# A change to a kernel

A Trainium2 kernel in raw Bass. Each change is traced through the code before it is run; then its result is given, and at the end why.

## The inputs

From the reference program:

~~~python
D_MODEL = 1024
BATCH = 1
SEQ = 512
DEPTH = 1
FOX_HEADS = 4
FOX_HEAD_DIM = D_MODEL // 16
RET_HEADS = 4
RET_HEAD_DIM = D_MODEL // 16
GDN_HEADS = 4
GDN_HEAD_DIM = D_MODEL // 8
FOX_WIDTH = FOX_HEADS * FOX_HEAD_DIM
RET_WIDTH = RET_HEADS * RET_HEAD_DIM
GDN_WIDTH = GDN_HEADS * GDN_HEAD_DIM
D_MIX = FOX_WIDTH + RET_WIDTH + GDN_WIDTH
Q_BLOCK = 128
RET_CHUNK = 128
GDN_CHUNK = 64
CONV_WIDTH = 4
RET_ANGLE_BASE = 10000.0
N_GROUPS = 4
EXPERTS_PER_GROUP = 8
TOP_K_EXPERTS = 2
EXPERT_FF = D_MODEL // 4
NORM_EPS = 1e-6
IN_SPLITS = (FOX_WIDTH, FOX_WIDTH, FOX_WIDTH, FOX_HEADS,
             RET_WIDTH, RET_WIDTH, RET_WIDTH, RET_WIDTH,
             GDN_WIDTH, GDN_WIDTH, GDN_WIDTH, GDN_WIDTH, GDN_HEADS, GDN_HEADS)
D_IN = sum(IN_SPLITS)
kernel_name = "hybrid_fox_retnet_gdn_hmoe"
F32 = jnp.float32
~~~

The reference program's inputs, by name, type and shape:

~~~text
x: float32 [1, 512, 1024]
norm1_w: float32 [1, 1024]
w_in: float32 [1, 1024, 3852]
fox_forget_bias: float32 [1, 4]
gdn_conv_w: float32 [1, 4, 1536]
gdn_a_log: float32 [1, 4]
gdn_dt_bias: float32 [1, 4]
gdn_norm_w: float32 [1, 128]
w_out: float32 [1, 1024, 1024]
norm2_w: float32 [1, 1024]
router_group_w: float32 [1, 1024, 4]
router_group_b: float32 [1, 4]
router_expert_w: float32 [1, 1024, 32]
router_expert_b: float32 [1, 4, 8]
expert_w1: float32 [1, 4, 8, 1024, 256]
expert_w3: float32 [1, 4, 8, 1024, 256]
expert_w2: float32 [1, 4, 8, 256, 1024]
final_norm_w: float32 [1024]
~~~

## The kernel

This version passes the check below. Parts that the changes do not touch are left out, as marked.

~~~python
from contextlib import ExitStack
import math
import numpy as np
import concourse.bass as bass
from concourse import mybir
F32 = mybir.dt.float32
F32R = mybir.dt.float32r
BF16 = mybir.dt.bfloat16
I32 = mybir.dt.int32
U32 = mybir.dt.uint32
ACT = mybir.ActivationFunctionType
ALU = mybir.AluOpType
AX_X = mybir.AxisListType.X
P = 128
D = 1024
S = 512
T = S // P
KC = D // P
HK = KC // 2
# ... lines 20 to 29 left out
TURNED = [u // 2 % 2 for u in range(PAIRS)]
HALVES = [(u + PAIRS, u) if TURNED[u] else (u, u + PAIRS) for u in range(PAIRS)]
# ... lines 32 to 37 stand in the diff
WMAX = 260
GROUPS = [("n", "zb", GZ + 260, 260), ("n", "fv", FV, 260),
# ... lines 40 to 43 left out
GIDX = {g[1]: i for i, g in enumerate(GROUPS)}
NIN = len(GROUPS)
GR_IN = 2 * NIN
OUTB = [(0, 512), (512, 256), (768, 256)]
NOUT = len(OUTB)
QUARTERS = [(0, 1), (4, 5), (6, 7), (2, 3)]
GRANULES = [(i // 2, i % 2, 2, tuple(range(i % 2 * HK, i % 2 * HK + HK)), GROUPS[i // 2][2], GROUPS[i // 2][3], GROUPS[i // 2][0])
# ... lines 51 to 55 left out
for _g, (_n, _i, _parts, _, _, _, _kind) in enumerate(GRANULES):
    _at += _i < _parts - 1
    PART_DONE[_g] = _at if _i < _parts - 1 else ("y", _n, (2 if _n == NIN else T - 1) if _kind == "n" else 1)
# ... lines 59 to 65 stand in the diff
AFTER[14].append(("ss", 0))
AFTER[15] += [("ssT", 0), ("dec", 0), ("dec", 1)]
AFTER[16] += [("ss", 1), ("kt", 0), ("kt", 1), ("ssT", 1), ("kt", 2), ("ktv", 0), ("ktv", 1), ("ktv", 2), ("decx", 0)]
# ... lines 69 to 88 left out
RT = {3: 0, 6: 1}
MT = [4, 5, 6, 7, 2, 3]
# ... lines 91 to 103 stand in the diff
            elif task[0] in ("ss", "ssT"):
                b.append(task)
            elif task[0] == "kt":
# ... lines 107 to 111 left out
            elif task[0] == "lv":
                _, pr, lv = task
# ... lines 114 to 149 left out
BANK = {}
# ... lines 151 to 156 left out
        BANK[_name] = (_base + _b, _uses[_b])
# ... lines 158 to 163 left out
CONST = {}
# ... lines 165 to 170 left out
NCONST = _at
RING = 4096
NSTAY = CONST["tri"][0]
def constant_table():
# ... lines 175 to 179 left out
    row, col = r[:, None], r[None, :]
# ... lines 181 to 210 left out
    put("desc", np.tile(NE - np.arange(NE), (P, 1)))
    put("gdesc", np.tile(NG - np.arange(NG), (P, 1)))
# ... lines 213 to 219 stand in the diff
    C0 = 1056
    R1 = 29 * KB
    R2 = R1 + 32 * KB
    RM = R2 + 29 * KB
    R7 = RM + 16 * KB
    R8 = R7 + 12 * KB
    R9 = R8 + 12 * KB
    R5 = R9 + 20 * KB
    R4 = R5 + 8 * KB
    R3 = R4 + 20 * KB
    with ExitStack() as ctx:
        def at(name, shape, offset, dt=F32):
            return nc.alloc_sbuf_tensor_at(name, shape, dt, offset=BASE + offset)
        def sem(name):
            return ctx.enter_context(nc.semaphore(name))
        arena = ctx.enter_context(nc.sbuf_tensor("arena", [P, (229344 - BASE) // 4 - 16], F32))
        CT = at("CT", [P, NCONST], C0)
# ... lines 237 to 240 left out
        tri, ident, strict = const("tri"), const("ident"), const("strict")
# ... lines 242 to 248 left out
        q0 = 64
        assert C0 + NCONST * 4 <= R1
        PDT = at("PDT", [P, 4], q0 + 32)
        PAE = at("PAE", [P, 8], q0 + 64)
# ... lines 253 to 261 stand in the diff
        late = (GR - 1) % 3, (GR - 1) % 2
        raw = [at(f"raw{i}", [P, HK, WMAX], R2 + (0 if i == late[0] else 3 + (i - late[0]) % 3) * gsz) for i in range(3)]
        whi = [at(f"whi{i}", [P, HK, WMAX], R2 + (1 if i == late[1] else 3) * gsz, F32R) for i in range(2)]
# ... lines 265 to 274 left out
        X0 = at("X0", [P, T, D], RM)
# ... lines 276 to 280 left out
        osq = at("osq", [P, T, 256], R7 + 4 * KB)
        fqT = at("fqT", [P, 2, S], R8)
# ... lines 283 to 292 stand in the diff
        sst = nrm[0]
        rtmp = [at(f"rtmp{i}", [P, T, NH, 32], R9 + (8 + 2 * i) * KB) for i in range(4)]
        FX = [R9 + (8 + 2 * i) * KB for i in range(6)] + [R1 + (20 + 2 * i) * KB for i in range(6)]
# ... lines 296 to 298 left out
        small = at("small", [P, 1024], R9 + 16 * KB)
# ... lines 300 to 324 left out
        ssx, rx = keep[:, 0:4], keep[:, 4:8]
# ... lines 326 to 335 left out
        cum = sml(336, 48)
        _, egc, tl, etl, bgc, sp8 = sml(384, 16), sml(400, 16), sml(416, 16), sml(432, 16), sml(448, 16), sml(464, 32)
# ... lines 338 to 353 stand in the diff
        cum_done = sem("cum_done"); rows_done = sem("rows_done"); cexp_done = sem("cexp_done")
        vb_done = sem("vb_done"); s_bw = sem("s_bw"); s_cB = sem("s_cB"); s_gB = [sem(f"s_gB{t}") for t in range(T)]; xe_done = sem("xe_done")
        sq_done = sem("sq_done"); root_done = sem("root_done"); ss_read = sem("ss_read"); kt_done = sem("kt_done")
        d_raw = sem("d_raw"); d_exp = sem("d_exp"); og_done = sem("og_done"); or_done = sem("or_done"); ds_ready = sem("ds_ready")
        di_ready = sem("di_ready"); qg_ready = sem("qg_ready")
        uinit = sem("uinit")
        y_copied = sem("y_copied")
        rot_done = sem("rot_done")
        sx_ready = sem("sx_ready"); pe_ready = sem("pe_ready"); pf_ready = sem("pf_ready"); foxh_done = sem("foxh_done"); gsq_read = sem("gsq_read"); scores_read = sem("scores_read")
        zg_done = sem("zg_done"); sqr_done = sem("sqr_done"); ssr_done = sem("ssr_done"); rtr_done = sem("rtr_done")
        mixr_done = sem("mixr_done"); mixg_done = sem("mixg_done"); rk_done = sem("rk_done"); silu2_done = sem("silu2_done"); s_x2 = sem("s_x2in")
        s_out = sem("s_out")
        def psum(name):
            return pb[BANK[name][0]]
# ... lines 368 to 374 left out
        def raw_of(g):
            return part(raw[g % 3] if g < LATE else raw_late[g % 3], g)
        def high_of(g):
            return part(whi[g % 2] if g < TIGHT else whi_tight[g % 2], g)
        def low_of(g):
            if g % 2:
                return part(wlo[1] if g < TIGHT else wlo_tight, g)
            return part(wlo[0] if g < LATE else wlo_late, g)
# ... lines 383 to 387 left out
        def wait_full(e, name):
            b, n = BANK[name]
            e.wait_ge(full[b], n + 1)
        def wait_read(e, name):
            b, n = BANK[name]
            e.wait_ge(free[b], n + 1)
        def release(ins, name):
            return ins.then_inc(free[BANK[name][0]], 1)
        tcol = {"v0": 8, "v1": 10, "k0": 4, "k1": 6, "q0": 0, "q1": 2}
        CONVN = {"v0": 0, "v1": 2, "k0": 4, "k1": 6, "q0": 8, "q1": 10}
# ... lines 398 to 412 left out
        xT = at("xT", [P, KC, P], 173 * KB)
# ... lines 414 to 435 left out
        zt = at("zt", [P, D], R3 + 32 * KB)
# ... lines 437 to 439 left out
        gm, gmx, gsum, gp, _, _, mm1, e2, den, gate0, gate1, ss2, r2, ssf, rf = (r1(i) for i in range(15))
# ... lines 441 to 449 left out
        h2d = nc.dram_tensor("h2d", [S, D], F32, kind="Internal")
        yd = nc.dram_tensor("yd", [2 * S, D], F32, kind="Internal")
# ... lines 452 to 458 stand in the diff
        w1_full = [sem(f"w1_full{i}") for i in range(4)]
        w3_full = [sem(f"w3_full{i}") for i in range(4)]
        w2_full = [sem(f"w2_full{i}") for i in range(3)]
        sel_ready = sem("sel_ready"); idx_full = sem("idx_full"); idx_ready = sem("idx_ready"); gathered = [sem(f"gathered{i}") for i in range(3)]
        xt_full = sem("xt_full"); xt_ready = sem("xt_ready"); up_full = sem("up_full"); gate_full = sem("gate_full"); sa_ready = sem("sa_ready"); loop_self = sem("loop_self"); next_rank = sem("next_rank"); pool_step = sem("pool_step")
        hid_ready = sem("hid_ready"); ht_full = sem("ht_full"); ht_ready = sem("ht_ready")
        oyA = sem("oyA"); oyB = sem("oyB"); scattered = [sem(f"scattered{i}") for i in range(2)]; s_fn = sem("s_fn")
        s_y = [sem(f"s_y{t}") for t in range(T)]
        s_zero = sem("s_zero"); zero_set = sem("zero_set"); gw_ready = sem("gw_ready"); tok_ready = sem("tok_ready"); rows_half = sem("rows_half"); first_half = sem("first_half"); w3_half = sem("w3_half"); fn_full = sem("fn_full"); w1_half = sem("w1_half")
        selt_full = sem("selt_full"); last_full = sem("last_full"); yy_done = sem("yy_done")
        FNB = (1, 2)
        LAST = [(0, 3), (4, 7), (5, 6), (0, 3)]
        acc_done = sem("acc_done")
        ssf_done = sem("ssf_done"); fin_done = sem("fin_done")
        def third(p, u):
            return p * (6 if u % 3 == 0 else 5) + u // 3
        def passes(e, unit, start):
# ... lines 476 to 478 left out
            with e.Fori(0, n) as p:
                for u in range(PAIRS):
                    unit(p, u)
                e.sem_inc(pass_done, 1)
# ... lines 483 to 487 left out
        block = ctx.enter_context(nc.Block())
        @block.sync
# ... lines 490 to 512 stand in the diff
                             (PRB[:, 0:NG], rgb[0:1, :].broadcast_to([P, NG])),
                             (PRB[:, NG:], reb.rearrange("a g e -> a (g e)").broadcast_to([P, NE])),
                             (PGN[:, :], gnw[0:1, :].broadcast_to([P, P]))):
                sp.dma_start(dst, src).then_inc(s_par, 16)
# ... lines 517 to 528 left out
            sp.wait_ge(zero_set, 1)
# ... lines 530 to 578 left out
            for n in range(NOUT):
# ... lines 580 to 585 left out
                cs = slice(OUTB[n][0], sum(OUTB[n]))
# ... lines 587 to 603 left out
            with sp.Fori(0, n) as p:
                for u in range(PAIRS - 3):
                    U = p * PAIRS + u
# ... lines 607 to 634 left out
            for t in range(T):
                for i in range(2):
                    sp.wait_ge(fin_done, 2 * t + i + 1)
                    cs = slice(i * 512, (i + 1) * 512)
                    sp.dma_start(outv[t][:, cs], yt[t][:, 1, cs]).then_inc(s_out, 16)
            sp.wait_ge(s_out, 32 * T)
        @block.tensor
        def _(pe):
            order = {0: list(ORDER_A), 1: list(ORDER_B)}
            def begin(name):
                b, n = BANK[name]
                assert order[b // 4].pop(0) == name, name
                if n:
                    pe.wait_ge(free[b], n)
                return pb[b]
            def end(ins, name):
# ... lines 651 to 656 stand in the diff
                    name = ("y", n, b)
# ... lines 658 to 666 stand in the diff
                            o = ps[:, 0:w]
                            terms = ((hHi[:, kc, tk], hi[:, c, :]), (hHi[:, kc, tk], lo[:, c, :]),
                                     (hLo[:, kc, tk], hi[:, c, :]))
                        else:
                            ch = slice(b * P, (b + 1) * P)
                            o = ps[:, :]
                            terms = ((hi[:, c, ch], hHi[:, kc, :]), (hi[:, c, ch], hLo[:, kc, :]),
                                     (lo[:, c, ch], hHi[:, kc, :]))
                        for i, (l, r) in enumerate(terms):
                            m = pe.matmul(o, l, r, start=(at == 0 and c == 0 and i == 0),
                                          stop=(at == parts - 1 and kc == chunks[-1] and i == 2), skip_group_check=True)
                    if at == parts - 1:
                        end(m, name)
                    if at < parts - 1 and b == (tiles[-1] if kind == "n" else 1):
# ... lines 681 to 686 stand in the diff
                    o = ps[:, h * P:(h + 1) * P]
                    m = f(h, o)
                end(m, name)
            def blocks(name, f, parts=(UP, DN)):
# ... lines 691 to 693 left out
                        m = f(h, r, ps[r, h * HB:(h + 1) * HB])
                end(m, name)
# ... lines 696 to 702 stand in the diff
                elif k[0] == "gcum":
# ... lines 704 to 724 left out
                elif k[0] == "prep":
                    t = k[1]
                    tk = slice(t * P, (t + 1) * P)
# ... lines 728 to 735 left out
                elif k[0] == "lv":
                    _, pr, lv = k
# ... lines 738 to 756 left out
                elif k[0] == "fin":
                    for i in range(2):
                        t = 2 * k[1] + i
                        wait_read(pe, ("Up", t, LEVELS - 1))
# ... lines 761 to 790 stand in the diff
                    w = (t + 1) * P
                    two = [begin(("fS", k, i)) for i in range(2)]
# ... lines 793 to 826 left out
                if k in RO:
# ... lines 828 to 830 left out
                    for j in range(T):
                        for i in range(2):
                            wait_read(pe, ("rS", 2 * pr + i, j))
                        for i in range(2):
                            h = 2 * pr + i
                            m = pe.matmul(ps[i * HD:(i + 1) * HD, j * P:S], rv[:, j, h * HD:(h + 1) * HD],
                                          retP[i][:, POFF[j]:POFF[j] + PW[j]], start=(j == 0), stop=(j == T - 1),
                                          skip_group_check=True)
# ... lines 839 to 891 left out
            def logits(n, i):
# ... lines 893 to 897 left out
                for t in range(T):
                    m = pe.matmul(ps[:, t * (NG + NE):(t + 1) * (NG + NE)], x2T[:, c, t * P:(t + 1) * P],
                                  rw[:, c, :], start=(c == 0 and t == 0), stop=(c == KC - 1),
                                  skip_group_check=True)
# ... lines 902 to 957 left out
            def columns(rows, q, at, a, b):
                for t in range(T):
                    m = pe.matmul(pb[0][:, at + a:at + b], rows[:, t, :, :], TG[:, t, q:q + 1, a:b], start=(t == 0), stop=(t == T - 1),
                                  skip_group_check=True)
# ... lines 962 to 989 left out
            def norm_rows(chunks):
                for c in chunks:
                    m = pe.matmul(pb[FNB[c // HK]][:, (c % HK) * P:(c % HK + 1) * P],
                                  ident[0:KC, c:c + 1].broadcast_to([KC, P]), fnr[:, :], start=True, stop=True,
                                  skip_group_check=True)
# ... lines 995 to 1066 left out
        def weight_high(e, g):
            e.wait_ge(raw_full[g % 3], 16 * (g // 3 + 1))
            if g >= 2:
                used = PART_DONE[g - 2]
                if isinstance(used, int):
                    e.wait_ge(half_used, used)
                else:
                    wait_full(e, used)
            e.activation(high_of(g), raw_of(g), ACT.Copy).then_inc(whi_done, 1)
        @block.scalar
        def _(act):
            cnt = [0]
            def link(ins):
# ... lines 1080 to 1112 stand in the diff
                    for t in range(T):
# ... lines 1114 to 1120 stand in the diff
                        elif what == "zb":
                            cp(mix[:, t, GW + 260:D], ps[:, 0:252])
# ... lines 1123 to 1127 left out
                        else:
                            i = cp({"rq": rq, "rk": rk, "rv": rv}[what][:, t, :], ps[:, 0:256])
# ... lines 1130 to 1155 stand in the diff
                            if h >= 2:
                                act.wait_ge(vb_done, h - 1)
                        else:
                            dst = (kT if what[0] == "k" else qT)[:, h, :]
                        act.activation(dst, cacc[i % 2][:, :], ACT.Silu).then_inc(silu_done, 1)
                        if b == 0 and what != "q1":
                            weight_high(act, 2 * n + 4)
                        if what[0] != "v":
                            act.wait_ge(silu_done, i + 1)
                            act.activation(nrm[i - 4][:, :], dst, ACT.Square).then_inc(sq_done, 1)
            def task(k):
# ... lines 1167 to 1193 left out
                elif k[0] == "silu":
                    act.wait_ge(z_in, 3)
                    act.activation(mix[:, :, 256:D], mix[:, :, 256:D], ACT.Silu).then_inc(silu2_done, 1)
# ... lines 1197 to 1214 left out
                for t in (t0, t0 + 1):
                    act.activation(gB[t], gB[t], ACT.Exp).then_inc(xe_done, 1)
# ... lines 1217 to 1223 stand in the diff
                    if k == ("fin", 0):
                        decay_rows(2)
# ... lines 1226 to 1233 left out
            for k in range(KSTEPS):
                if k < NFOX:
                    pr, t = FOX[k]
                    w = (t + 1) * P
                    for i in range(2):
# ... lines 1239 to 1242 left out
                        act.activation(Pf[k % 2][i][:, 0:w], Sx[k % 2][i][:, 0:w], ACT.Exp, scale=HD ** -0.5,
                                       bias=nmx[:, u:u + 1], accum_out=rs[:, u:u + 1]).then_inc(pe_ready, 1)
# ... lines 1245 to 1288 left out
            def squares_and_columns(n):
                for t in range(T):
                    wait_read(act, ("y", NIN + n, t))
                    for j in range(OUTB[n][0] // 256, sum(OUTB[n]) // 256):
                        link(act.activation(sqj[:, :], x2[:, t, j * 256:(j + 1) * 256], ACT.Square,
                                            accum_out=ssp[:, 4 * t + j:4 * t + j + 1]))
# ... lines 1295 to 1318 left out
            def turned(U):
# ... lines 1320 to 1324 left out
            def unit(p, u):
# ... lines 1326 to 1334 left out
                act.activation(hidT[:, :, :], pb[4][:, 0:2 * P].rearrange("p (c n) -> p c n", n=P), ACT.Copy).then_inc(ht_ready, 1)
# ... lines 1336 to 1339 left out
            for t in range(T):
                act.wait_ge(acc_done, t + 1)
                act.activation(jk[:, :], yt[t][:, 0, :], ACT.Square, accum_out=ssf[:, t:t + 1]).then_inc(ssf_done, 1)
                act.wait_ge(ssf_done, 2 * t + 1)
                act.activation(ssf[:, t:t + 1], ssf[:, t:t + 1], ACT.Sqrt, scale=1.0 / D, bias=eps).then_inc(ssf_done, 1)
        @block.gpsimd
        def _(pool):
            cnt = [0]
            def link(ins):
                cnt[0] += 1
                ins.then_inc(pool_self, 1)
                pool.wait_ge(pool_self, cnt[0])
            def weight_low(g):
                pool.wait_ge(whi_done, g + 1)
# ... lines 1354 to 1360 stand in the diff
                    t = k[1]
                    i = t % 2
                    tk = slice(t * P, (t + 1) * P)
                    wait_full(pool, ("QK", t))
                    pool.wait_ge(xe_done, t + 1)
                    pool.tensor_tensor(two(qT[:, :, tk]), two(qT[:, :, tk]), gB[t], ALU.mult).then_inc(qg_ready, 1)
# ... lines 1367 to 1378 left out
            def rotary(r, n):
                pool.wait_ge(y_copied, n + 1)
# ... lines 1381 to 1463 left out
            for t in range(T):
                pool.wait_ge(s_y[t], 16)
                pool.tensor_tensor(yt[t][:, 0, :], yt[t][:, 0, :], yt[t][:, 1, :], ALU.add).then_inc(yy_done, 1)
        @block.vector
        def _(dve):
            cnt = [0]
            def link(ins):
                cnt[0] += 1
                ins.then_inc(dve_self, 1)
# ... lines 1473 to 1533 stand in the diff
                dve.wait_ge(s_par, 16 * 6)
                dtv = PDT[:, :].unsqueeze(1).broadcast_to([P, T, 4])
# ... lines 1536 to 1559 left out
                link(dve.tensor_tensor(lfc[:, 8:12], lfc[:, 4:8], lf[:, 4:8], ALU.add))
                dve.tensor_tensor(lfc[:, 12:16], lfc[:, 8:12], lf[:, 8:12], ALU.add).then_inc(gates_done, 1)
# ... lines 1562 to 1567 stand in the diff
                    wait_full(dve, k)
                    dve.tensor_copy(cum, psum(k)[:, 0:48]).then_inc(cum_done, 1)
# ... lines 1570 to 1573 left out
                    dve.wait_ge(free[BANK[k][0]], BANK[k][1] + 1)
                    dve.sem_inc(cum_done, 1)
                    dve.wait_ge(cexp_done, 1)
                    link(dve.tensor_tensor(bgc, beta, egc, ALU.mult))
                elif k[0] == "vt":
# ... lines 1579 to 1583 left out
                    dve.wait_ge(free[BANK[k][0]], BANK[k][1] + 1)
                    dve.sem_inc(vb_done, 1)
# ... lines 1586 to 1649 left out
                elif k[0] == "lv":
                    _, pr, lv = k
# ... lines 1652 to 1680 left out
            for k in range(KSTEPS):
                if k == min(WS):
                    state_sum(WS[k])
                if k < NFOX:
                    pr, t = FOX[k]
                    w = (t + 1) * P
                    for i in range(2):
# ... lines 1688 to 1695 left out
                        j = dve.tensor_tensor_reduce(out=Sx[k % 2][i][:, 0:w], in0=psum(name)[:, 0:w], in1=cB8[:, 2 * pr + i, 0:w],
                                                     scale=1.0, scalar=-3.0e38, op0=ALU.add, op1=ALU.max,
# ... lines 1698 to 1904 left out
            def turned(U):
# ... lines 1906 to 1912 left out
            def unit(p, u):
# ... lines 1914 to 1933 left out
                for i, done in enumerate((oyA, oyB)):
                    cs = slice(i * 512, (i + 1) * 512)
# ... lines 1936 to 1964 left out
            def finish(t):
                dve.wait_ge(ssf_done, 2 * t + 2)
                dve.reciprocal(rf[:, t:t + 1], ssf[:, t:t + 1]).then_inc(rf_done, 1)
                dve.wait_ge(rf_done, t + 1)
                for i, b in enumerate(FNB):
                    cs = slice(i * 512, (i + 1) * 512)
                    dve.scalar_tensor_tensor(out=yt[t][:, 1, cs], in0=yt[t][:, 0, cs], scalar=rf[:, t:t + 1], in1=pb[b][:, :],
                                             op0=ALU.mult, op1=ALU.mult).then_inc(fin_done, 1)
            for t in range(T):
                dve.wait_ge(yy_done, t + 1)
                dve.wait_ge(last_full, t + 1)
                for i, b in enumerate(LAST[t]):
                    cs = slice(i * 512, (i + 1) * 512)
                    j = dve.tensor_tensor(yt[t][:, 0, cs], pb[b][:, :], yt[t][:, 0, cs], ALU.add)
                j.then_inc(acc_done, 1)
# ... lines 1980 to 1986 stand in the diff
def kernel(**inputs):
    import numpy as _np
# ... lines 1989 to 1991 left out
    nc = _bacc.Bacc("TRN2", target_bir_lowering=False, num_devices=1, dynamic_dma_scratch_size=RING)
# ... lines 1993 to 2000 stand in the diff
            a = a.reshape(NE, P, 2 * D)[_np.array(HALVES)].transpose(0, 2, 1, 3).reshape(PAIRS, P, 4 * D)
        a = _np.ascontiguousarray(a)
        arrays[f"in_{name}_dram"] = a
        args.append(nc.dram_tensor(f"in_{name}_dram", a.shape, _mybir.dt.from_np(a.dtype), kind="ExternalInput").ap())
    for i, (shape, dtype) in enumerate(_OUTS):
        dt = _mybir.dt.from_np(_np.dtype(dtype))
        args.append(nc.dram_tensor(f"out_{i}_dram", shape, dt, kind="ExternalOutput").ap())
# ... lines 2008 to 2010 left out
~~~

## The check

Each version is built for the chip and then run in the instruction-level simulator with its race detector on. The run must end, and the outputs must be finite and agree with the reference within bounds. A version can fail by a data race, a semaphore race, a deadlock, NaN or inf, wrong values, a read of memory that it has not written, or a refusal by the build. The simulator fills memory that was never written with NaN and refuses most reads of bytes that still belong to an earlier tile. The race detector takes semaphore waits and drains, with what follows from them, as order. Queue order serves between TensorE's matmuls and transposes, except in the row-tile case below; on another engine it does not order a compute instruction's write after an earlier compute instruction's read, whatever the distance. It also counts as data races, when nothing orders them, two engines on one PSUM bank and 32-partition quadrant, reads included; two matmuls from different row tiles of one tiling mode into one bank and quadrant; and two Pool instructions in which different Q7 cores both read or both write the same 16 partitions, the cores being counted from each operand's start partition. A wait on an engine's compute instruction covers its earlier compute instructions. Most reads of SBUF or PSUM bytes last written under another tensor's name are refused, padding included.

## Change 1, to the kernel above

~~~diff
--- before.py
+++ after.py
@@ -32,6 +32,7 @@
 NEG = -1e30
 LEVELS = 6
 HB = P // 2
+WARM = 36
 FQ, FK, FV, FFG = 0, 256, 512, 768
 RQ, RK, RV, RG = 772, 1028, 1284, 1540
 GQ, GK, GV, GZ, GA, GB = 1796, 2308, 2820, 3332, 3844, 3848
@@ -59,7 +60,7 @@
 AFTER = {g: [] for g in range(GR_IN)}
 for _i in range(NIN):
     AFTER[2 * _i + 1].append(("evac", _i))
-AFTER[3].append(("gates",))
+AFTER[3] += [("gates",), ("rb",)]
 AFTER[5].append(("gcum",))
 AFTER[7][:0] = [("vt", 0), ("vt", 1)]
 AFTER[9][:0] = [("vt", 2), ("vt", 3)]
@@ -91,13 +92,13 @@
 PW = [S - j * P for j in range(T)]
 POFF = [sum(PW[:j]) for j in range(T)]
 def tensor_orders():
-    a, b = [("par",), ("nb", 0), ("nb", 1)], [("xT", t, i) for t in range(T) for i in range(2)]
+    a, b = [], []
     for g in range(GR_IN):
         if g % 2 == 0:
             kind = GROUPS[g // 2][0]
             a += [("y", g // 2, n) for n in range(T if kind == "n" else 2)]
         for task in AFTER[g]:
-            if task[0] == "vt":
+            if task[0] in ("rb", "vt"):
                 b.append(task)
             elif task[0] == "gcum":
                 b.append(task)
@@ -213,7 +214,7 @@
     put("eps", np.full((P, 1), EPS))
     put("eps128", np.full((P, 1), EPS * P))
     return c
-def build(nc, consts, x, n1w, w_in, foxb, convw, alog, dtb, gnw, w_out, n2w, rgw, rgb, rew, reb,
+def build(nc, consts, x, turned, lead, w_in, foxb, alog, dtb, gnw, w_out, n2w, rgw, rgb, rew, reb,
           ew1, ew3, ew2, fnw, out):
     KB = 1024
     BASE = RING + 128
@@ -253,9 +254,13 @@
         PAL, epsm = PAE[:, 0:4], PAE[:, 4:5]
         PFB = at("PFB", [P, 4], q0 + 96)
         PRB = at("PRB", [P, NG + NE], q0 + 128)
-        PCW = at("PCW", [P, 4, 12], q0 + 288)
         PGN = at("PGN", [P, P], q0 + 480)
         assert q0 + 480 + 512 <= C0
+        RB = at("RB", [P, S], 16 * KB)
+        yr = [at(f"yr{i}", [P, S], (18 + 2 * i) * KB) for i in range(2)]
+        lead_in = at("lead_in", [P, KC + 4 * 12], 22 * KB)
+        n1p, PCW = lead_in[:, 0:KC], lead_in[:, KC:].rearrange("p (k b) -> p k b", k=4)
+        assert C0 + NCONST * 4 <= 16 * KB
         hHi = at("hHi", [P, KC, S], R1, F32R)
         hLo = at("hLo", [P, KC, S], R1 + 16 * KB, F32R)
         gsz = HK * WMAX * 4
@@ -283,10 +288,9 @@
         fkT = at("fkT", [P, 2, S], R8 + 4 * KB)
         fv = at("fv", [P, T, 256], R8 + 8 * KB)
         cB8 = at("cB8", [P, NH, S], R9)
-        n1r = at("n1r", [1, D], R9 + 12 * KB)
-        PW48 = at("PW48", [4 * 12, P], R9)
         rqs = at("rqs", [P, 16], q0 - 64)
         junk = at("junk", [P, D], R9 + 8 * KB)
+        xt0 = at("xt0", [P, KC, S], R3 + 16 * KB)
         cacc = [at(f"cacc{i}", [P, S], R9 + (8 + 2 * i) * KB) for i in range(2)]
         vS = [at(f"vS{i}", [P, S], R9 + (12 + 2 * i) * KB) for i in range(2)]
         nrm = [at(f"nrm{i}", [P, S], (R4 if i < 4 else R5) + 2 * (i % 4) * KB) for i in range(8)]
@@ -338,16 +342,15 @@
         sp8 = sp8.rearrange("p (t n) -> p t n", t=T)
         lf, lfc = sml(496, 16), sml(608, 16)
         rowsG, rowsF = small[0:16, 640:768], small[0:16, 768:896]
-        onesr = small[0:1, 640:768]
         ssk, ssq, rks, br, bgr, etr = (sml(512 + 16 * i, 16) for i in range(6))
         pb = [ctx.enter_context(nc.psum_tensor(f"bank{i}", [P, 512], F32)) for i in range(8)]
         full = [sem(f"full{i}") for i in range(8)]
         free = [sem(f"free{i}") for i in range(8)]
-        s_const = sem("s_const"); s_const2 = sem("s_const2"); s_n1 = sem("s_n1"); s_cw = sem("s_cw"); s_par = sem("s_par")
+        s_const = sem("s_const"); s_lead = sem("s_lead"); s_xt = [sem(f"s_xt{i}") for i in range(3)]; s_par = sem("s_par")
         s_x = [sem(f"s_x{t}") for t in range(T)]
         raw_full = [sem(f"raw_full{i}") for i in range(3)]
         whi_done = sem("whi_done"); wlo_done = sem("wlo_done"); half_used = sem("half_used")
-        ssx_done = sem("ssx_done"); xn_done = sem("xn_done"); hhi_done = sem("hhi_done")
+        ssx_done = sem("ssx_done"); first_low = sem("first_low"); xlo_done = sem("xlo_done"); conv_step = sem("conv_step"); hhi_done = sem("hhi_done")
         act_self = sem("act_self"); dve_self = sem("dve_self"); pool_self = sem("pool_self")
         tap0_done = sem("tap0_done"); silu_done = sem("silu_done")
         z_in = sem("z_in"); gexp_in = sem("gexp_in"); gexp_done = sem("gexp_done"); gates_done = sem("gates_done")
@@ -452,7 +455,7 @@
         w1v, w3v = (e.rearrange("q p (a n) -> q p a n", a=2) for e in (ew1, ew3))
         outv = out[0].rearrange("(t p) d -> t p d", p=P)
         s_rw = sem("s_rw"); ss2_done = sem("ss2_done"); s_h2d = sem("s_h2d")
-        rf_done = sem("rf_done"); one_set = sem("one_set"); pass_done = sem("pass_done"); rw_ready = sem("rw_ready"); lg_used = sem("lg_used"); ssp_done = sem("ssp_done"); ssp_sum = sem("ssp_sum"); r2_done = sem("r2_done")
+        rf_done = sem("rf_done"); one_set = sem("one_set"); pass_done = sem("pass_done"); rw_ready = sem("rw_ready"); ssp_done = sem("ssp_done"); ssp_sum = sem("ssp_sum"); r2_done = sem("r2_done")
         rexp_in = sem("rexp_in"); rexp_done = sem("rexp_done")
         m_done = sem("m_done"); route_done = sem("route_done")
         slots_freed = sem("slots_freed")
@@ -490,23 +493,32 @@
         def _(sp):
             def tokens(t):
                 sp.dma_start(X0[:, t, :], x[0, t * P:(t + 1) * P, :]).then_inc(s_x[t], 16)
-            tokens(0)
-            tokens(1)
-            sp.dma_start(CT[:, 0:NSTAY], consts[:, 0:NSTAY]).then_inc(s_const, 16)
+            def turned_tokens(i):
+                sp.dma_start(xt0[:, 2 * i:2 * i + 2, :].rearrange("p c n -> p (c n)"),
+                             turned[:, 2 * i * S:(2 * i + 2) * S]).then_inc(s_xt[min(i, 2)], 16)
             def granule(g):
                 if g >= 3:
                     sp.wait_ge(wlo_done, g - 2)
+                if g == 3:
+                    sp.wait_ge(first_low, 1)
                 _, _, _, chunks, c0, w, _ = GRANULES[g]
                 src = w_in[0] if g < GR_IN else w_out[0]
                 sp.dma_start(raw_of(g),
                              src[chunks[0] * P:(chunks[-1] + 1) * P, c0:c0 + w].rearrange("(c p) n -> p c n", p=P)
                              ).then_inc(raw_full[g % 3], 16)
             granule(0)
-            for t in range(2, T):
-                tokens(t)
-            for g in (1, 2):
-                granule(g)
-            sp.dma_start(CT[:, NSTAY:], consts[:, NSTAY:]).then_inc(s_const2, 16)
+            turned_tokens(0)
+            turned_tokens(1)
+            granule(1)
+            turned_tokens(2)
+            turned_tokens(3)
+            tokens(0)
+            tokens(1)
+            granule(2)
+            tokens(2)
+            tokens(3)
+            sp.dma_start(CT[:, 0:NSTAY], consts[:, 0:NSTAY]).then_inc(s_const, 16)
+            sp.dma_start(CT[:, NSTAY:], consts[:, NSTAY:]).then_inc(s_const, 16)
             for dst, src in ((PDT[:, :], dtb[0:1, :].broadcast_to([P, 4])),
                              (PAL[:, :], alog[0:1, :].broadcast_to([P, 4])),
                              (PFB[:, :], foxb[0:1, :].broadcast_to([P, 4])),
@@ -651,6 +663,8 @@
                 ins.then_inc(full[BANK[name][0]], 1)
             def granule(g, ready=None, between=None, tiles=range(T)):
                 pe.wait_ge(wlo_done, g + 1)
+                if g == 1:
+                    pe.wait_ge(xlo_done, KC)
                 n, at, parts, chunks, _, w, kind = GRANULES[g]
                 hi, lo = high_of(g), low_of(g)
                 for b in tiles if kind == "n" else range(2):
@@ -658,9 +672,6 @@
                     if ready is not None:
                         ready(b)
                     ps = begin(name) if at == 0 else psum(name)
-                    if g == 0:
-                        wait_read(pe, ("xT", b, 0))
-                        wait_read(pe, ("xT", b, 1))
                     for c, kc in enumerate(chunks):
                         if kind == "n":
                             tk = slice(b * P, (b + 1) * P)
@@ -681,6 +692,21 @@
                         m.then_inc(half_used, 1)
                     if between is not None:
                         between(b)
+            def first_granule():
+                n, _, _, chunks, _, w, _ = GRANULES[0]
+                hi, lo = high_of(0), low_of(0)
+                tiles = [begin(("y", n, b)) for b in range(T)]
+                pe.wait_ge(first_low, 1)
+                for c, kc in enumerate(chunks):
+                    pe.wait_ge(xlo_done, kc + 1)
+                    if c == HK // 2:
+                        pe.wait_ge(wlo_done, 1)
+                    for b in range(T):
+                        tk = slice(b * P, (b + 1) * P)
+                        for i, (l, r) in enumerate(((hHi[:, kc, tk], hi[:, c, :]), (hHi[:, kc, tk], lo[:, c, :]),
+                                                    (hLo[:, kc, tk], hi[:, c, :]))):
+                            m = pe.matmul(tiles[b][:, 0:w], l, r, start=(c == 0 and i == 0), stop=False, skip_group_check=True)
+                m.then_inc(half_used, 1)
             def four(name, f):
                 ps = begin(name)
                 for h in range(NH):
@@ -696,7 +722,11 @@
             def mm(o, l, r):
                 return pe.matmul(o, l, r, start=True, stop=True)
             def task(k):
-                if k[0] == "vt":
+                if k[0] == "rb":
+                    pe.wait_ge(s_const, 32)
+                    pe.wait_ge(ssx_done, 3)
+                    four(k, lambda t, o: mm(o, rx[:, t:t + 1].broadcast_to([P, P]), ident))
+                elif k[0] == "vt":
                     h = k[1]
                     pe.wait_ge(silu_done, h + 1)
                     four(k, lambda t, o: pe.transpose(o, vS[h % 2][:, t * P:(t + 1) * P], ident))
@@ -761,30 +791,25 @@
                         pe.wait_ge(kt_done, NH)
                         four(("wT", t), lambda h, o: mm(o, kbg[:, t, h, :], Um[i][:, h, :]))
                         four(("u0", t), lambda h, o: mm(o, Um[i][:, h, :], vb[:, t, h, :]))
-            par = begin(("par",))
-            pe.wait_ge(one_set, 1)
-            pe.wait_ge(s_n1, 16)
-            for i in range(2):
-                name = ("nb", i)
-                end(pe.matmul(begin(name)[:, :], onesr, n1r[:, i * 512:(i + 1) * 512], start=True, stop=True), name)
-            pe.wait_ge(s_const, 16)
-            pe.wait_ge(s_cw, 16)
-            end(pe.transpose(par[:, 0:48], PW48[:, :], ident[0:48, 0:48]), ("par",))
-            def turn_tokens(t):
-                for i in range(2):
-                    pe.wait_ge(xn_done, 2 * t + i + 1)
-                    four(("xT", t, i), lambda c, o: pe.transpose(o, X0[:, t, (4 * i + c) * P:(4 * i + c + 1) * P], ident))
-            turn_tokens(0)
-            turn_tokens(1)
+            zb = zt.bitcast(BF16)
+            pe.wait_ge(zero_set, 1)
+            for _ in range(WARM):
+                pe.matmul(pb[7][:, 0:256], zb[:, 0:P], zb[:, 0:256], start=True, stop=True)
             for g in range(GR_IN):
-                granule(g, between=lambda b: turn_tokens(b + 2) if g == 0 and b + 2 < T else None)
+                if g:
+                    granule(g)
+                else:
+                    first_granule()
                 for k in AFTER[g]:
                     task(k)
             for i in range(4):
                 src = rq if i < 2 else rk
                 pe.wait_ge(rot_done, 1 if i < 2 else 2)
                 four(("rT", i), lambda t, o: pe.transpose(o, src[:, t, (i % 2) * P:(i % 2 + 1) * P], ident))
-            pe.wait_ge(y_copied, 6)
+            pe.wait_ge(y_copied, 4)
+            for n in (GIDX["fq"], GIDX["fk"]):
+                for b in range(2):
+                    wait_read(pe, ("y", n, b))
             def step(k):
                 if k < NFOX:
                     pr, t = FOX[k]
@@ -1080,33 +1105,28 @@
                 cnt[0] += 1
                 ins.then_inc(act_self, 1)
                 act.wait_ge(act_self, cnt[0])
-            act.dma_start(n1r[:, :], n1w[0:1, :]).then_inc(s_n1, 16)
-            act.dma_start(PW48[:, :], convw[0].rearrange("k (b p) -> (k b) p", p=P)).then_inc(s_cw, 16)
+            act.dma_start(lead_in[:, :], lead).then_inc(s_lead, 16)
             act.wait_ge(one_set, 1)
             act.activation(rs[0:1, 0:1], rs[0:1, 0:1], ACT.Sqrt)
             def squares(t):
                 act.wait_ge(s_x[t], 16)
                 link(act.activation(junk[:, :], X0[:, t, :], ACT.Square, accum_out=ssx[:, t:t + 1]))
-                act.activation(ssx[:, t:t + 1], ssx[:, t:t + 1], ACT.Sqrt, scale=1.0 / D, bias=epsm[:, :]).then_inc(ssx_done, 1)
-            def high_part(t):
-                for i in range(2):
-                    name = ("xT", t, i)
-                    wait_full(act, name)
-                    act.activation(hHi[:, 4 * i:4 * i + 4, t * P:(t + 1) * P],
-                                   psum(name)[:, :].rearrange("p (c n) -> p c n", n=P), ACT.Copy).then_inc(hhi_done, 1)
+            def high_part(c):
+                act.wait_ge(s_xt[min(c // 2, 2)], 16 if c < HK else 32)
+                act.activation(hHi[:, c, :], xt0[:, c, :], ACT.Copy, scale=n1p[:, c:c + 1]).then_inc(hhi_done, 1)
+            weight_high(act, 0)
+            act.wait_ge(s_lead, 16)
+            for c in range(HK):
+                high_part(c)
+            weight_high(act, 1)
+            for c in range(HK, KC):
+                high_part(c)
             squares(0)
             squares(1)
-            act.wait_ge(s_const, 16)
-            wait_full(act, ("par",))
-            release(act.activation(PCW[:, :, :].rearrange("p k b -> p (k b)"), pb[BANK[("par",)][0]][:, 0:48], ACT.Copy), ("par",))
-            weight_high(act, 0)
-            high_part(0)
-            squares(2)
-            high_part(1)
-            squares(3)
-            high_part(2)
-            weight_high(act, 1)
-            high_part(3)
+            weight_high(act, 2)
+            act.wait_ge(ssx_done, 1)
+            act.activation(ssx, ssx, ACT.Sqrt, scale=1.0 / D, bias=epsm[:, :]).then_inc(ssx_done, 1)
+            act.wait_ge(ssx_done, 3)
             def evac(n):
                 kind, what, _, w = GROUPS[n]
                 if kind == "n":
@@ -1114,7 +1134,7 @@
                         name = ("y", n, t)
                         wait_full(act, name)
                         ps = psum(name)
-                        cp = lambda dst, src: act.activation(dst, src, ACT.Copy)
+                        cp = lambda dst, src: act.activation(dst, src, ACT.Copy, scale=rx[:, t:t + 1])
                         if what == "fv":
                             cp(fv[:, t, :], ps[:, 0:256])
                             i = cp(FFT[:, t, :], ps[:, 256:260])
@@ -1130,26 +1150,19 @@
                         release(i, name)
                     act.wait_ge(free[BANK[name][0]], BANK[name][1] + 1)
                     act.sem_inc(y_copied, 1) if what not in ("zb", "za", "rg") else act.sem_inc(z_in, 1)
-                elif what in ("fq", "fk"):
-                    for b in range(2):
-                        name = ("y", n, b)
-                        wait_full(act, name)
-                        release(act.activation((fqT if what == "fq" else fkT)[:, b, :], psum(name)[:, :], ACT.Copy), name)
-                    act.wait_ge(free[BANK[name][0]], BANK[name][1] + 1)
-                    act.sem_inc(y_copied, 1)
-                else:
+                elif what in CONVN:
                     for b in range(2):
                         name = ("y", n, b)
                         blk = tcol[what] + b
                         i = CONVN[what] + b
-                        wait_full(act, name)
+                        act.wait_ge(conv_step, 2 * i + 1)
                         if i >= 2:
                             act.wait_ge(silu_done, i - 1)
-                        act.activation(cacc[i % 2][:, :], psum(name)[:, :], ACT.Copy,
+                        act.activation(cacc[i % 2][:, :], yr[i % 2][:, :], ACT.Copy,
                                        scale=PCW[:, 3, blk:blk + 1]).then_inc(tap0_done, 1)
                     for b in range(2):
                         i = CONVN[what] + b
-                        wait_read(act, ("y", n, b))
+                        act.wait_ge(conv_step, 2 * i + 2)
                         h = i % 4
                         if what[0] == "v":
                             dst = vS[h % 2][:, :]
@@ -1217,7 +1230,7 @@
             for g in range(GR_IN):
                 plain = g % 2 and GROUPS[g // 2][1] not in CONVN
                 behind = [k for k in AFTER[g] if k[0] == "xt" or k == ("fin", 0)]
-                if not plain and not behind and (g % 2 or g < 2 or GROUPS[g // 2 - 1][1] not in CONVN):
+                if g and not plain and not behind and (g % 2 or GROUPS[g // 2 - 1][1] not in CONVN):
                     weight_high(act, g + 2)
                 for k in AFTER[g]:
                     task(k)
@@ -1354,7 +1367,10 @@
                 pool.tensor_tensor(low_of(g), raw_of(g), high_of(g).bitcast(F32), ALU.subtract).then_inc(wlo_done, 1)
             def bc(m):
                 return m.unsqueeze(1).broadcast_to([P, NH, P])
-            weight_low(0)
+            pool.wait_ge(whi_done, 1)
+            hc = slice(HK // 2, HK)
+            pool.tensor_tensor(low_of(0)[:, hc, :], raw_of(0)[:, hc, :], high_of(0)[:, hc, :].bitcast(F32),
+                               ALU.subtract).then_inc(wlo_done, 1)
             weight_low(1)
             def task(k):
                 if k[0] == "prep":
@@ -1473,61 +1489,54 @@
                 dve.wait_ge(dve_self, cnt[0])
             def v4(name):
                 return psum(name)[:, :].rearrange("p (h n) -> p h n", h=NH)
-            dve.memset(onesr, 1.0)
+            dve.memset(zt[:, :], 0.0).then_inc(zero_set, 1)
             dve.memset(rs[0:1, 0:1], 1.0)
             dve.memset(epsm[:, :], EPS).then_inc(one_set, 1)
-            dve.memset(zt[:, :], 0.0).then_inc(zero_set, 1)
             for i in range(2):
                 dve.memset(Um[i][DN, :, UP], 0.0)
             for one_ahead in (idx_full, idx_ready, xt_full, xt_ready, xt_ready, gate_full, sa_ready, up_full, hid_ready, ht_full, ht_ready, oyA, oyB):
                 dve.sem_inc(one_ahead, 1)
-            def normalize(t):
-                dve.wait_ge(ssx_done, t + 1)
-                link(dve.reciprocal(rx[:, t:t + 1], ssx[:, t:t + 1]))
-                for i in range(2):
-                    cs = slice(i * 512, (i + 1) * 512)
-                    if t == 0:
-                        wait_full(dve, ("nb", i))
-                    dve.scalar_tensor_tensor(out=X0[:, t, cs], in0=X0[:, t, cs], scalar=rx[:, t:t + 1], in1=psum(("nb", i))[:, :],
-                                             op0=ALU.mult, op1=ALU.mult).then_inc(xn_done, 1)
-                if t == T - 1:
-                    dve.wait_ge(xn_done, 2 * T)
-                    for i in range(2):
-                        dve.sem_inc(free[BANK[("nb", i)][0]], 1)
-            def token_low(t):
-                for i in range(2):
-                    name = ("xT", t, i)
-                    dve.wait_ge(hhi_done, 2 * t + i + 1)
-                    tk = slice(t * P, (t + 1) * P)
-                    cs = slice(4 * i, 4 * i + 4)
-                    j = dve.tensor_tensor(hLo[:, cs, tk], psum(name)[:, :].rearrange("p (c n) -> p c n", n=P),
-                                          hHi[:, cs, tk].bitcast(F32), ALU.subtract)
-                    release(j, name)
-            normalize(0)
-            normalize(1)
-            token_low(0)
-            normalize(2)
-            token_low(1)
-            normalize(3)
-            token_low(2)
-            token_low(3)
+            dve.wait_ge(whi_done, 1)
+            hc = slice(0, HK // 2)
+            dve.tensor_tensor(low_of(0)[:, hc, :], raw_of(0)[:, hc, :], high_of(0)[:, hc, :].bitcast(F32),
+                              ALU.subtract).then_inc(first_low, 1)
+            for c in range(KC):
+                dve.wait_ge(hhi_done, c + 1)
+                dve.scalar_tensor_tensor(out=hLo[:, c, :], in0=xt0[:, c, :], scalar=n1p[:, c:c + 1],
+                                         in1=hHi[:, c, :].bitcast(F32), op0=ALU.mult, op1=ALU.subtract).then_inc(xlo_done, 1)
+            for t in (2, 3):
+                dve.wait_ge(s_x[t], 16)
+                j = dve.tensor_tensor_reduce(out=X0[:, t, :], in0=X0[:, t, :], in1=X0[:, t, :], scale=1.0, scalar=0.0,
+                                             op0=ALU.mult, op1=ALU.add, accum_out=ssx[:, t:t + 1])
+            j.then_inc(ssx_done, 1)
+            dve.wait_ge(ssx_done, 2)
+            dve.reciprocal(rx, ssx).then_inc(ssx_done, 1)
             def evac(n):
                 kind, what, _, _ = GROUPS[n]
+                if what in ("fq", "fk"):
+                    for b in range(2):
+                        name = ("y", n, b)
+                        wait_full(dve, name)
+                        release(dve.tensor_tensor((fqT if what == "fq" else fkT)[:, b, :], psum(name)[:, :], RB[:, :], ALU.mult), name)
                 if what not in CONVN:
                     return
                 for b in range(2):
                     name = ("y", n, b)
                     i = CONVN[what] + b
                     blk = tcol[what] + b
+                    wait_full(dve, name)
+                    release(dve.tensor_tensor(yr[i % 2][:, :], psum(name)[:, :], RB[:, :], ALU.mult), name)
+                    wait_read(dve, name)
+                    dve.sem_inc(conv_step, 1)
                     dve.wait_ge(tap0_done, i + 1)
                     a = cacc[i % 2]
                     for s in (1, 2, 3):
-                        j = dve.scalar_tensor_tensor(out=a[:, s:S], in0=psum(name)[:, 0:S - s],
+                        j = dve.scalar_tensor_tensor(out=a[:, s:S], in0=yr[i % 2][:, 0:S - s],
                                                      scalar=PCW[:, 3 - s, blk:blk + 1], in1=a[:, s:S],
                                                      op0=ALU.mult, op1=ALU.add)
                         if s < 3:
                             link(j)
-                    release(j, name)
+                    j.then_inc(conv_step, 1)
             def gates():
                 dve.wait_ge(y_copied, 1)
                 dve.wait_ge(z_in, 1)
@@ -1562,6 +1571,10 @@
             def task(k):
                 if k[0] == "evac":
                     evac(k[1])
+                elif k[0] == "rb":
+                    wait_full(dve, k)
+                    release(dve.tensor_copy(RB[:, :], psum(k)[:, :]), k)
+                    wait_read(dve, k)
                 elif k[0] == "gates":
                     gates()
                 elif k[0] == "gcum":
@@ -1980,7 +1993,7 @@
                 if t:
                     finish(t - 1)
             finish(T - 1)
-_INS = ["x", "norm1_w", "w_in", "fox_forget_bias", "gdn_conv_w", "gdn_a_log", "gdn_dt_bias", "gdn_norm_w", "w_out",
+_INS = ["x", "turned", "lead", "w_in", "fox_forget_bias", "gdn_a_log", "gdn_dt_bias", "gdn_norm_w", "w_out",
         "norm2_w", "router_group_w", "router_group_b", "router_expert_w", "router_expert_b",
         "expert_w1", "expert_w3", "expert_w2", "final_norm_w"]
 _OUTS = [((1, S, D), "float32")]
@@ -1993,8 +2006,11 @@
     table = constant_table()
     arrays = {"const_dram": table}
     args = [nc.dram_tensor("const_dram", table.shape, _mybir.dt.from_np(table.dtype), kind="ExternalInput").ap()]
+    laid = {"turned": _np.asarray(inputs["x"])[0].T.reshape(KC, P, S).transpose(1, 0, 2).reshape(P, KC * S),
+            "lead": _np.concatenate([_np.asarray(inputs["norm1_w"])[0].reshape(KC, P).T,
+                                     _np.asarray(inputs["gdn_conv_w"])[0].reshape(4, 12, P).transpose(2, 0, 1).reshape(P, 48)], 1)}
     for name in _INS:
-        a = _np.asarray(inputs[name])
+        a = _np.asarray(laid[name] if name in laid else inputs[name])
         if name in ("expert_w1", "expert_w3"):
             a = a.reshape(NE, KC, P, FF)[_np.array(HALVES)].transpose(0, 3, 1, 2, 4).reshape(PAIRS, P, 2 * KC * FF)
         if name == "expert_w2":
~~~

### Trace

1. Hunks in order.
- WARM=36. AFTER[3] gains ("rb",). The tensor orders lose par, nb and xT, and rb joins order b.
- Arguments n1w and convw go; turned and lead come.
- SBUF: RB at 16 KB, yr0/yr1 at 18 and 20 KB, lead_in at 22 KB, xt0 at R3+16 KB. n1r, PW48 and onesr go.
- Semaphores: s_lead, s_xt[3], first_low, xlo_done and conv_step come; s_const2, s_n1, s_cw, xn_done and lg_used go.
- SP: new DMA order; both constant DMAs increment s_const.
- PE: first_granule, rb, warm-up on bank 7; y_copied wait 6 becomes 4, plus waits on fq/fk.
- ACT: high_part per chunk, squares 0/1, one Sqrt, evacuation scaled by rx, new conv waits.
- Pool and DVE split the low part of granule 0. DVE does squares 2/3, the reciprocal, RB, and the fq/fk and conv scaling.
- Host: builds turned and lead.

2. Mathematics. Before, tokens were normalized and then projected. Now hHi+hLo = x·n1, and 1/rms is applied to the projection. Kind "n" has tokens on partitions, so `scale=rx[:, t:t + 1]` is correct. The transposed kind needs a row over tokens: `mm(o, rx[:, t:t + 1].broadcast_to([P, P]), ident)` gives out[m,n] = sum_k rx[k]·I[k,n] = rx[n] for tile t. RB is therefore right, and DVE multiplies both fq/fk and the conv inputs by it. The conv mixes tokens, so scaling must come first; yr is scaled before the taps. Host: x.T as (KC,P,S) → (P,KC·S) matches xt0. lead is [128, 8+48], with k before b, as `"p (k b) -> p k b"` reads it.

3. Space. RB occupies 16–18 KB, yr 18–22 KB, lead_in 224 bytes from 22 KB; R1 is 29 KB, and an assert keeps the constants below 16 KB. R3 = 29+32+29+16+12+12+20+8+20 = 178 KB, so xt0 is 194–210 KB and zt begins at 210 KB. These do not collide. Where Um lies is not printed; its early memset against the xt0 DMA cannot be checked here.

4. Token load and split. Chunks 0,1 wait s_xt[0]≥16, chunks 2,3 s_xt[1]≥16, chunks 4–7 s_xt[2]≥32, which is both DMAs on that semaphore. The Trainium skill says only the full count of a DMA means landed; 32 of 32 satisfies that. DVE waits `hhi_done, c + 1`, which carries ACT's waits on s_xt and s_lead. PE waits `xlo_done, kc + 1`; for c=0 that is 1, for c=3 it is 4; granule 1 waits 8.

5. Granule 0 weights. ACT makes the high part (whi_done 1). DVE takes chunks 0–1 into first_low, Pool chunks 2–3 into wlo_done. PE waits first_low before c=0 and wlo_done 1 at c==2. Can raw[0] be overwritten too soon? Granule 3's DMA waits wlo_done 1 and first_low 1, so both low-part readers are finished, and ACT's high part with them, since both waited for whi_done 1. The count agrees with PART_DONE[0]=1.

6. PSUM in first_granule. With par, nb and xT removed, order a begins with ("y",0,0..3), so four begins open four first uses in four separate banks. Each has one start at c=0, i=0; granule 1 continues with start false because at=1. Two groups never share a bank, so the zero-region rule is kept.

7. Warm-up. `zero_set` is waited before reading zt; bf16 zeros go into bank 7, columns 0:256. Nobody reads those results, and bank 7's later users are PE writes first, on the same queue; the warm-up matmuls have full rows.

8. ssx chain. DVE's t=3 reduction increments ssx_done to 1, covering t=2. ACT's two squares are linked, then it waits 1 and its Sqrt makes 2. DVE waits 2; its reciprocal makes 3. ACT and PE wait 3. Each value has one producer. X0 rows 2 and 3 are overwritten with squares; earlier they were overwritten with normalized data, so the residual cannot have relied on them. If mix shares RM, ACT's first evacuation follows ssx_done 3.

9. Does ACT stall in a cycle? weight_high(2) waits for PE's first_granule, which needs chunks 0–3 and wlo_done 1 only, all issued earlier. The later loop skips g=0 through `if g and`, so whi_done counts are not doubled; for g≥2 the condition is as before.

10. Conv. For i=0 DVE writes yr0, waits the release, and sem_inc makes conv_step 1; ACT's tap0(0) waits 1; DVE's last tap makes 2. For i=1: 3, then 4; Silu(0) waits 2, Silu(1) waits 4. In general 2i+1 and 2i+2. Could the sequencer's sem_inc overtake the previous tap's increment? `wait_read(dve, name)` waits for the newer tensor_tensor, which covers the tap. Is yr0's rewrite at i=2 ordered after the third tap of i=0? DVE waited tap0_done 2 at i=1; ACT gave that after conv_step≥3, which contains the increment 2 of that tap. ACT's own read of yr0 is covered by tap0_done 1. For the last, i=11, 23 and 24 follow the same rule.

11. RB and fq/fk. RB is copied and `wait_read(dve, k)` is passed in AFTER[3]; the printed groups before that point are zb and fv, both kind n. PE's rb has waited s_const 32 and ssx_done 3. DVE's tensor_tensor takes one PSUM input, which is legal. PE waits on the release of all four fq/fk tiles. y_copied now counts fv, rq, rk, rv: 4. Rotary's `y_copied, n + 1` has call sites left out; if they counted fq/fk they would break, but that cannot be settled.

12. Constants. PE reads ident only after rb, and vt, gcum and later tasks follow it. s_const2 vanishes without a removed wait on it. Any remaining mention in left-out lines would raise a name error, and a left-out wait at s_const 16 would be ambiguous; neither is visible. Whether gates on DVE reads a constant before rb is also left out.

13. Weighing. Every printed new buffer has an ordered producer and reader, the counts match, and no printed cycle exists. The riskiest access is DVE's rewrite of yr, closed by `act.wait_ge(conv_step, 2 * i + 1)` together with DVE's tap0_done wait. The residual risk is in unseen references to s_const2, y_copied counts and SBUF overlaps. The forecast is a pass.

Verdict before the run: it passes the check (chance of passing: 70 in 100).

### Result

The version passed the check. It also gave the right result on a Trainium2 chip.

## Why change 1 passed

A near version failed with a data race:

~~~text
RaceCondition: Single-core race (core 0)
WRITE(junk1_88) without proper synchronization with prior op WRITE(junk1_88) which is DVE instruction #15, but this WRITE is only synchronized with DVE instructions through #3.
Prior Instruction I-6265 : DVE TENSOR_TENSOR_REDUCE wait:S[s_x2]>=16 out=[dt.float32@junk1_88_set:[[1024, 128], [1, 1024]], dt.float32@keep_147_set+2:[[136, 128], [1, 1]]] in=[dt.float32@X0_75_set+2048:[[4096, 128], [1, 1024]], dt.float32@X0_75_set+2048:[[4096, 128], [1, 1024]], 0, 1] isa_opcode=174 verify=True op_name=TENSOR_TENSOR_REDUCE rd1_en=True subdim=0 shape=CustomDveShape.TTSS imm2=0.0 row=1 perf_max=0 stateful=False 
[cut]
~~~

From that version to this one:

~~~diff
--- before.py
+++ after.py
@@ -290,5 +290,5 @@
         cB8 = at("cB8", [P, NH, S], R9)
         rqs = at("rqs", [P, 16], q0 - 64)
-        junk = [at(f"junk{i}", [P, D], R9 + (8 + 4 * i) * KB) for i in range(2)]
+        junk = at("junk", [P, D], R9 + 8 * KB)
         xt0 = at("xt0", [P, KC, S], R3 + 16 * KB)
         cacc = [at(f"cacc{i}", [P, S], R9 + (8 + 2 * i) * KB) for i in range(2)]
@@ -1111,5 +1111,5 @@
             def squares(t):
                 act.wait_ge(s_x[t], 16)
-                link(act.activation(junk[0][:, :], X0[:, t, :], ACT.Square, accum_out=ssx[:, t:t + 1]))
+                link(act.activation(junk[:, :], X0[:, t, :], ACT.Square, accum_out=ssx[:, t:t + 1]))
             def high_part(c):
                 act.wait_ge(s_xt[min(c // 2, 2)], 16 if c < HK else 32)
@@ -1507,5 +1507,5 @@
             for t in (2, 3):
                 dve.wait_ge(s_x[t], 16)
-                j = dve.tensor_tensor_reduce(out=junk[1][:, :], in0=X0[:, t, :], in1=X0[:, t, :], scale=1.0, scalar=0.0,
+                j = dve.tensor_tensor_reduce(out=X0[:, t, :], in0=X0[:, t, :], in1=X0[:, t, :], scale=1.0, scalar=0.0,
                                              op0=ALU.mult, op1=ALU.add, accum_out=ssx[:, t:t + 1])
             j.then_inc(ssx_done, 1)
~~~

The easiest place to break was DVE's loop `for t in (2, 3):`. It issues two reductions whose only waits are `dve.wait_ge(s_x[t], 16)`, with no wait between them that covers the first reduction, so they must not write the same bytes. Here `out=X0[:, t, :]` gives row 2, then row 3, and `accum_out=ssx[:, t:t + 1]` gives separate columns. Each reduction overwrites only its own input row. ACT's squares read rows 0 and 1 and write `junk`, each followed by the wait in `link`.

The near version wrote both results to `junk[1][:, :]`. Its message names `junk1_88`, written and then written again. The prior op is the TENSOR_TENSOR_REDUCE I-6265, which waits on `s_x2` and reads X0 at offset 2048, row 2. The later op is cut from the message; it is likely the t=3 reduction, since only that loop writes `junk[1]`. The message states the rule: the second write was synchronized with DVE only through instruction #3, and the first was #15, so DVE queue order did not count.

Overwriting X0 is safe in the printed code, as the earlier kernel also overwrote it in `normalize`. Whether the near version's race would harm a chip was not run; in the printed lines nobody reads `junk[1]`.

The trace in hindsight. The forecast was right, but the deciding place was only brushed. Step 8 records that "X0 rows 2 and 3 are overwritten with squares" without asking whether the two unwaited DVE writes share bytes, which is what the near version got wrong. Step 13 names the rewrite of yr as riskiest; its closing lines do hold.

Step 9 is false in "needs chunks 0–3 and wlo_done 1 only": PE also waits `first_low` 1 in `first_granule`, and `zero_set` 1 before it. No cycle follows.

Step 6's "four separate banks" rests on the left-out bank map. The pass settles the doubts of steps 3, 11, 12 and 13: Um against xt0, the y_copied call sites, and leftover references to `s_const2`.

To carry over. When a loop of DVE reductions keeps only `accum_out`, check where the unwanted full-size `out` goes on each trip: two trips with neither a DVE wait that covers the earlier reduction nor an explicit drain on DVE between them need different bytes, even if nobody reads them.
